# A change to a kernel

A Trainium2 kernel in raw Bass for eight cores. Each change is traced through the code before it is run; then its result is given, and at the end why.

## The reference

~~~python
import jax, jax.numpy as jnp
from jax import lax
import numpy as np
D_MODEL = 1024
BATCH = 8
SEQ = 4096
DEPTH = 2
D_MIX = D_MODEL
D_FOURIER = D_MIX // 2
F_GROUPS = 4
F_GROUP_DIM = D_FOURIER // F_GROUPS
D_GLA_V = D_MIX - D_FOURIER
GLA_HEADS = 4
DV_HEAD = D_GLA_V // GLA_HEADS
DK_HEAD = DV_HEAD // 2
D_GLA_K = GLA_HEADS * DK_HEAD
GATE_RANK = 16
GATE_LOGIT_NORMALIZER = 16.0
CHUNK = 64
D_FF = -(-8 * D_MODEL // (3 * 256)) * 256
EPS = 1e-6
IN_SIZES = (D_FOURIER, D_GLA_K, D_GLA_K, D_GLA_V, D_GLA_V, GATE_RANK, GATE_RANK)
IN_COLS = sum(IN_SIZES)
IN_OFFSETS = tuple(int(o) for o in np.cumsum(IN_SIZES)[:-1])
def rmsnorm(x, w):
    xf = x.astype(jnp.float32)
    y = xf * lax.rsqrt(jnp.mean(xf * xf, axis=-1, keepdims=True) + EPS)
    return (y * w.astype(jnp.float32)).astype(x.dtype)
def fourier_mix(u):
    b, s, _ = u.shape
    uf = u.astype(jnp.float32).reshape(b, s, F_GROUPS, F_GROUP_DIM)
    y = jnp.fft.fftn(uf, axes=(1, 3), norm="ortho").real
    return y.reshape(b, s, D_FOURIER).astype(u.dtype)
def gla_chunked(q, k, v, log_a):
    b, h, s, dk = q.shape
    dv = v.shape[-1]
    n = s // CHUNK
    q = q.reshape(b, h, n, CHUNK, dk)
    k = k.reshape(b, h, n, CHUNK, dk)
    v = v.reshape(b, h, n, CHUNK, dv)
    cum = jnp.cumsum(log_a.reshape(b, h, n, CHUNK, dk), axis=3)
    cum_last = cum[:, :, :, -1:, :]
    q_e = q * jnp.exp(cum)
    k_e = k * jnp.exp(-cum)
    k_end = k * jnp.exp(cum_last - cum)
    mask = jnp.tril(jnp.ones((CHUNK, CHUNK), dtype=bool))
    att = jnp.where(mask, jnp.einsum('bhnid,bhnjd->bhnij', q_e, k_e), 0.0)
    o_intra = jnp.einsum('bhnij,bhnjv->bhniv', att, v)
    chunk_state = jnp.einsum('bhnjd,bhnjv->bhndv', k_end, v)
    decay = jnp.exp(cum_last[:, :, :, 0, :])
    def step(state, inp):
        dec, cs = inp
        return state * dec[..., None] + cs, state
    init = jnp.zeros((b, h, dk, dv), q.dtype)
    _, prev = lax.scan(step, init, (jnp.moveaxis(decay, 2, 0), jnp.moveaxis(chunk_state, 2, 0)))
    prev = jnp.moveaxis(prev, 0, 2)
    o_inter = jnp.einsum('bhnid,bhndv->bhniv', q_e, prev)
    return (o_intra + o_inter).reshape(b, h, s, dv)
def gla_bidirectional(h_in, qp, kp, vp, gp, af, ab, w_af, b_af, w_ab, b_ab, w_onorm):
    b, s, _ = qp.shape
    dt = qp.dtype
    heads = lambda t, d: t.astype(jnp.float32).reshape(b, s, GLA_HEADS, d).transpose(0, 2, 1, 3)
    q = heads(qp, DK_HEAD) * (DK_HEAD ** -0.5)
    k = heads(kp, DK_HEAD)
    v = heads(vp, DV_HEAD)
    la_f = jax.nn.log_sigmoid((af @ w_af + b_af).astype(jnp.float32)) / GATE_LOGIT_NORMALIZER
    la_b = jax.nn.log_sigmoid((ab @ w_ab + b_ab).astype(jnp.float32)) / GATE_LOGIT_NORMALIZER
    la_f = heads(la_f, DK_HEAD)
    la_b = heads(la_b, DK_HEAD)
    o_fwd = gla_chunked(q, k, v, la_f)
    flip = lambda t: jnp.flip(t, axis=2)
    o_bwd = flip(gla_chunked(flip(q), flip(k), flip(v), flip(la_b)))
    o = (o_fwd + o_bwd).transpose(0, 2, 1, 3)
    o = rmsnorm(o, w_onorm)
    g = jax.nn.silu(gp.astype(jnp.float32)).reshape(b, s, GLA_HEADS, DV_HEAD)
    return (o * g).reshape(b, s, D_GLA_V).astype(dt)
def setup_inputs(seed: int = 0) -> dict:
    key = jax.random.key(seed)
    ks = jax.random.split(key, 16)
    nrm = lambda k, shape, scale: jax.random.normal(k, shape, jnp.float32) * scale
    gain = lambda k: 1.0 + 0.02 * jax.random.normal(k, (DEPTH, D_MODEL), jnp.float32)
    return {
        "x": jax.random.normal(ks[0], (BATCH, SEQ, D_MODEL), jnp.float32),
        "norm_mix_pre": gain(ks[1]),
        "w_in": nrm(ks[2], (DEPTH, D_MODEL, IN_COLS), D_MODEL ** -0.5),
        "w_alpha_fwd": nrm(ks[3], (DEPTH, GATE_RANK, D_GLA_K), GATE_RANK ** -0.5),
        "b_alpha_fwd": nrm(ks[4], (DEPTH, D_GLA_K), 0.1),
        "w_alpha_bwd": nrm(ks[5], (DEPTH, GATE_RANK, D_GLA_K), GATE_RANK ** -0.5),
        "b_alpha_bwd": nrm(ks[6], (DEPTH, D_GLA_K), 0.1),
        "gla_out_norm": 1.0 + 0.02 * jax.random.normal(ks[7], (DEPTH, DV_HEAD), jnp.float32),
        "w_out": nrm(ks[8], (DEPTH, D_MIX, D_MODEL), D_MIX ** -0.5),
        "norm_mix_post": gain(ks[9]),
        "norm_ffn_pre": gain(ks[10]),
        "w_ffn_gate": nrm(ks[11], (DEPTH, D_MODEL, D_FF), D_MODEL ** -0.5),
        "w_ffn_up": nrm(ks[12], (DEPTH, D_MODEL, D_FF), D_MODEL ** -0.5),
        "w_ffn_down": nrm(ks[13], (DEPTH, D_FF, D_MODEL), D_FF ** -0.5),
        "norm_ffn_post": gain(ks[14]),
    }
def reference(x, norm_mix_pre, w_in, w_alpha_fwd, b_alpha_fwd, w_alpha_bwd, b_alpha_bwd,
              gla_out_norm, w_out, norm_mix_post, norm_ffn_pre, w_ffn_gate, w_ffn_up,
              w_ffn_down, norm_ffn_post):
    for l in range(DEPTH):
        h = rmsnorm(x, norm_mix_pre[l])
        p = h @ w_in[l]
        fp, qp, kp, vp, gp, af, ab = jnp.split(p, IN_OFFSETS, axis=-1)
        y_f = fourier_mix(fp)
        y_g = gla_bidirectional(h, qp, kp, vp, gp, af, ab, w_alpha_fwd[l], b_alpha_fwd[l],
                                w_alpha_bwd[l], b_alpha_bwd[l], gla_out_norm[l])
        m = jnp.concatenate([y_f, y_g], axis=-1) @ w_out[l]
        x = x + rmsnorm(m, norm_mix_post[l])
        h2 = rmsnorm(x, norm_ffn_pre[l])
        f = (jax.nn.silu(h2 @ w_ffn_gate[l]) * (h2 @ w_ffn_up[l])) @ w_ffn_down[l]
        x = x + rmsnorm(f, norm_ffn_post[l])
    return x
~~~

## The kernel

This version passes the check below. Parts that the changes do not touch are left out, as marked.

~~~python
import numpy as np
import ml_dtypes
import concourse.bass as bass
import concourse.mybir as mybir
from concourse.bass_utils import run_bass_kernel_spmd
F32 = mybir.dt.float32
BF16 = mybir.dt.bfloat16
AF = mybir.ActivationFunctionType
ALU = mybir.AluOpType
S = 4096
D = 1024
NT = S // 128
DFF = 2816
NF = DFF // 128
INC = 2080
EPS = 1e-6
DEPTH = 2
NG = 2 * NT
ARENA_COLS = 52736
FOLD = [(0, 0), (0, 1), (1, 0), (1, 1), (2, 0), (2, 1), (3, 0), (3, 1)]
# ... lines 21 to 29 stand in the diff
        self.sem = nc.alloc_semaphore(name)
        self.table = {}
        self.plan = plan.get(name)
    def __call__(self, *key):
        self.n += self.step
        self.table[key] = self.n
# ... lines 36 to 41 left out
    def wait_ge(self, sig, *key):
        v = sig.at(*key)
        if self.met.get(sig.name, 0) < v:
            self.met[sig.name] = v
            self.e.wait_ge(sig.sem, v)
def emit(nc, plan):
    sigs = {}
    def sig(name, step=1):
        sigs[name] = Sig(nc, name, plan, step)
        return sigs[name]
    def dma_sigs(name, n):
        return [sig(name + str(i), 16) for i in range(n)]
# ... lines 54 to 63 left out
    w_out = dt_in("w_out", [DEPTH, D, D])
    norm_mix_post = dt_in("norm_mix_post", [DEPTH, D])
    norm_ffn_pre = dt_in("norm_ffn_pre", [DEPTH, D])
    w_gate = dt_in("w_ffn_gate", [DEPTH, D, DFF])
    w_up = dt_in("w_ffn_up", [DEPTH, D, DFF])
    w_down = dt_in("w_ffn_down", [DEPTH, DFF, D])
    norm_ffn_post = dt_in("norm_ffn_post", [DEPTH, D])
# ... lines 71 to 80 left out
    c_mask = dt_in("c_mask", [2, 128, 512])
# ... lines 82 to 88 stand in the diff
    k_d = scratch("k_d", [S, 256], BF16)
# ... lines 90 to 95 stand in the diff
    class Space:
        def __init__(self, lo, hi):
            self.p, self.hi = lo, hi
        def f32(self, cols, parts=128):
            a = self.p
            self.p += cols
            assert self.p <= self.hi, (self.p, self.hi)
            return arena[0:parts, a:a + cols]
        def bf16(self, cols, parts=128):
            a = self.p
            self.p += (cols + 1) // 2
            assert self.p <= self.hi, (self.p, self.hi)
            return arena[0:parts, a:self.p].bitcast(BF16)
        def ring(self, n, cols, dt=F32, parts=128):
            return [self.f32(cols, parts) if dt == F32 else self.bf16(cols, parts) for _ in range(n)]
    R1, R2, R3 = 1600, 17984, 26176
    sp = Space(0, R1)
    identb, onesb = sp.bf16(128), sp.bf16(128)
    nw = sp.f32(32)
    wpost = sp.f32(1024)
# ... lines 116 to 119 left out
    nwv = nw.rearrange("p (l k c) -> p l k c", l=2, k=2)
    sp = Space(R1, R2)
# ... lines 122 to 126 left out
    sp = Space(R2, ARENA_COLS)
# ... lines 128 to 143 left out
    YTs = arena[:, R2:R3].bitcast(BF16).rearrange("p (g s) -> p g s", g=4)
# ... lines 145 to 147 left out
    ygv = ygT.rearrange("p (h s) -> p h s", h=4)
    OTv = OT.rearrange("p (h s) -> p h s", h=4)
    sp = Space(R3, ARENA_COLS)
# ... lines 151 to 158 left out
    R_sg = sp.ring(3, 512, BF16)
    R_ex = sp.ring(2, 256)
    R_lap = sp.ring(3, 256, BF16)
    R_Ek = sp.ring(3, 256)
    R_ke = sp.ring(3, 256, BF16)
    R_EqT = sp.ring(5, 512, F32, 64)
    R_EkT = sp.ring(3, 512, F32, 64)
    R_qeT = sp.ring(6, 512, BF16, 64)
    R_keT = sp.ring(3, 512, BF16, 64)
    R_att = sp.ring(4, 512, BF16)
    R_prev = sp.ring(4, 512, BF16, 64)
    R_tmps = sp.ring(2, 512, F32, 64)
    R_osum = sp.ring(5, 512)
    R_sq = sp.ring(3, 512, BF16)
# ... lines 173 to 197 stand in the diff
        return psum[:, b0 * 512:(b0 + 2) * 512]
    def tok(n):
        return slice(n * 128, (n + 1) * 128)
    def ss_col(l, what, tl):
        c = l * 128 + {"a": 0, "d": 32, "e": 64, "f": 96}[what] + tl
# ... lines 203 to 209 left out
    s_hb = sig("dve_hb")
    s_phase = sig("phase_end")
    s_x = dma_sigs("x_in", 4)
    s_stage = dma_sigs("stage_in", 4)
    s_wact = sig("act_wcast")
    s_wdve = sig("dve_wcast")
# ... lines 216 to 221 left out
    s_tr = sig("pe_tr")
    s_hT = sig("act_hT")
    s_hTe = sig("dve_hT")
# ... lines 225 to 233 left out
    s_psF = sig("pe_wfold")
# ... lines 235 to 245 left out
    s_ex, s_lap, s_EqT, s_EkT, s_Ek = (sig("act_" + n) for n in ("ex", "lap", "EqT", "EkT", "Ek"))
# ... lines 247 to 262 stand in the diff
    s_u = sig("dve_u")
    s_down = sig("pe_down")
# ... lines 265 to 288 left out
    def x_of(l):
        return (x_in, xb_d) if l == 0 else (xb_d, y_out)
# ... lines 291 to 298 left out
    def pe_prog(e):
        w = Waits(e)
        def transposes(l, t, j):
            tp = bank[j % 2].bitcast(BF16)
# ... lines 303 to 317 left out
        for l in range(DEPTH):
            for j in range(4):
                transposes(l, 0, j)
            for t in range(8):
                u = t * 21
                hTv = a_hTv[t % 2]
# ... lines 324 to 335 left out
                if t == 0:
                    block(0)
                    w.wait_ge(s_mz, l)
                    def turn(c):
# ... lines 340 to 343 left out
                        tp = bank[c % 2].bitcast(BF16)
# ... lines 345 to 394 left out
            for u, (r, c, h) in enumerate(SEQ):
# ... lines 396 to 398 left out
                cs = slice(c * 128, (c + 1) * 128)
# ... lines 400 to 425 left out
            for s in range(-2, NG + 13):
# ... lines 427 to 466 left out
                if in_range(gi):
                    dr = gi // NT
# ... lines 469 to 473 left out
                    for h in range(4):
                        i = e.matmul(bank[2][0:64, tok(h)], lhsT=lap[:, h * 64:(h + 1) * 64], rhs=trd, start=True, stop=True)
                    i.then_inc(*s_pc(l, gi))
                gi = s
                if in_range(gi):
                    dr = gi // NT
                    w.wait_ge(s_laT[gi % 4], l, gi)
                    if gi >= 1:
# ... lines 482 to 560 stand in the diff
        def sumsq(l, what, tl, src, junk):
            col = ss_col(l, what, tl)
            e.activation(out=junk, in_=src, func=AF.Square, accum_out=col).then_inc(*s_sq(l, what, tl))
            w.wait_ge(s_sq, l, what, tl)
            e.activation(out=col, in_=col, func=AF.Sqrt, scale=1.0 / D, bias=EPS).then_inc(*s_rms(l, what, tl))
        w.wait_ge(s_ss0)
        w.wait_ge(s_const, 7)
        for l in range(DEPTH):
            def norm_a(t):
                for j in range(4):
                    w.wait_ge(s_x[j], l, t)
                    if t > 0:
                        w.wait_ge(s_tr, l, "a", t - 1, j)
                    sumsq(l, "a", t + 8 * j, a_xt[j], a_hb[j])
            def cast_in(bi):
                lo, hi = WBLK[bi]
                for kk, c in wblk_chunks(bi):
                    if kk % 2:
                        w.wait_ge(s_stage[kk % 4], l, "in", kk)
                        e.activation(out=winv[:, c, lo:hi], in_=a_stage[kk % 4][:, 0:hi - lo], func=AF.Copy, scale=nwv[:, l, 0, c:c + 1]).then_inc(*s_wact(l, "in", kk))
            def hT_a(t):
                for j in range(4):
                    w.wait_ge(s_tr, l, "a", t, j)
                    if t >= 2:
                        w.wait_ge(s_psA, l, (t - 2) * 21 + 20)
                    e.copy(out=a_hTv[t % 2][:, :, j * 128:(j + 1) * 128], in_=bank[j % 2].bitcast(BF16).rearrange("p (c t) -> p c t", c=8)).then_inc(*s_hT(l, t, j))
# ... lines 587 to 637 left out
            for s in range(-2, NG + 13):
# ... lines 639 to 648 left out
                if in_range(gi):
                    dr, n, tk = gi_of(gi)
                    if dr == 0:
                        w.wait_ge(s_po, l, gi)
                        e.copy(out=OTv[:, :, tk], in_=h4(bank[5 + gi % 2])).then_inc(*s_OT(l, gi))
# ... lines 654 to 659 left out
                if in_range(gi):
# ... lines 661 to 663 left out
                    e.copy(out=R_prev[(gi + 1) % 4], in_=state).then_inc(*s_prev(l, gi))
# ... lines 665 to 678 left out
                if in_range(gi):
# ... lines 680 to 682 left out
                    if gi >= 3:
# ... lines 684 to 746 stand in the diff
            col = ss_col(l, what, tl)
            w.wait_ge(s_rms, l, what, tl)
# ... lines 749 to 760 stand in the diff
                for j in range(4):
                    tl = t + 8 * j
                    col = rinv(l, "a", tl)
                    e.tensor_scalar(out=a_hb[j], in0=a_xt[j], scalar1=col, scalar2=None, op0=ALU.mult).then_inc(*s_hb(l, "a", tl))
            def cast_in(bi):
                lo, hi = WBLK[bi]
                for kk, c in wblk_chunks(bi):
                    if kk % 2 == 0:
                        w.wait_ge(s_stage[kk % 4], l, "in", kk)
                        e.tensor_scalar(out=winv[:, c, lo:hi], in0=a_stage[kk % 4][:, 0:hi - lo], scalar1=nwv[:, l, 0, c:c + 1], scalar2=None, op0=ALU.mult).then_inc(*s_wdve(l, "in", kk))
            def bfly(t, lo, hi):
# ... lines 772 to 774 left out
                B, N, A, R = slice(0, 252), slice(252, 256), slice(256, 512), slice(252, 512)
                add, sub = ALU.add, ALU.subtract
# ... lines 777 to 841 left out
            for s in range(-2, NG + 13):
                gi = s - 12
                if in_range(gi) and gi >= NT:
                    dr, n, tk = gi_of(gi)
                    t1 = R_t1[gi % 2]
# ... lines 847 to 850 left out
                    e.tensor_tensor(out=ygv[:, :, tk], in0=h4(t1), in1=h4(R_sg[gi % 3]), op=ALU.mult).then_inc(*s_yg(l, gi))
                gi = s - 9
                if in_range(gi) and gi >= NT:
# ... lines 854 to 858 left out
                    e.tensor_tensor(out=h4(R_osum[gi % 5]), in0=h4(bank[5 + gi % 2]), in1=OTv[:, :, tk], op=ALU.add).then_inc(*s_osum(l, gi))
                gi = s - 6
                if in_range(gi):
# ... lines 862 to 869 left out
                    e.tensor_tensor(out=tmps, in0=state, in1=bank[4][0:64, :], op=ALU.add).then_inc(*s_tmps(l, gi))
# ... lines 871 to 873 left out
                    e.tensor_tensor(out=att, in0=bank[3], in1=mask[:, dr * 512:(dr + 1) * 512], op=ALU.mult).then_inc(*s_att(l, gi))
# ... lines 875 to 878 left out
                    e.tensor_tensor(out=h4(state), in0=h4(tmps), in1=h4(EqT)[:, :, dcol:dcol + 1].to_broadcast([64, 4, 128]), op=ALU.mult).then_inc(*s_state(l, gi))
                gi = s - 4
                if in_range(gi):
                    w.wait_ge(s_EqT, l, gi)
                    w.wait_ge(s_lqk[gi % 4], l, gi, "kt")
                    if gi >= 6:
# ... lines 885 to 923 stand in the diff
                    w.wait_ge(s_up, l, n)
# ... lines 925 to 942 stand in the diff
        for l in range(DEPTH):
            e.memset(YB[:, :, 0, 252:256], 0.0)
# ... lines 945 to 950 stand in the diff
                    e.dma_start(out=qT_d[h].rearrange("d (j t p) -> d j t p", j=4, t=8)[:, :, t, :], in_=qsv[(h % 2) * 64:(h % 2) * 64 + 64, h // 2, :].rearrange("p (j q) -> p j q", j=4)).then_inc(*s_oq(l, t, h))
# ... lines 952 to 961 left out
                    e.dma_start(out=sgT_d[h].rearrange("d (j t p) -> d j t p", j=4, t=8)[:, :, t, :], in_=sgv[:, h, :].rearrange("p (j q) -> p j q", j=4)).then_inc(*s_osg(l, t, h))
# ... lines 963 to 968 stand in the diff
            phase_end(e, w, "pool", l, "B")
            e.dma_start(out=walpha[0:16, 0:256], in_=w_af[l]).then_inc(*s_wal(l, 0))
            e.dma_start(out=walpha[0:16, 256:512], in_=w_ab[l]).then_inc(*s_wal(l, 1))
# ... lines 972 to 977 stand in the diff
                        w.wait_ge(s_state, l, gi - 1)
# ... lines 979 to 983 left out
                if in_range(gi):
# ... lines 985 to 988 left out
                    e.tensor_tensor(out=R_keT[gi % 3], in0=R_kT[gi % 4], in1=R_EkT[gi % 3], op=ALU.mult).then_inc(*s_keT(l, gi))
                    w.wait_ge(s_Ek, l, gi)
                    if gi >= 3:
                        w.wait_ge(s_pk, l, gi - 3)
# ... lines 993 to 1009 stand in the diff
            e.dma_start(out=aT_d[a, 16:17, :], in_=c_ones[0:32, :].rearrange("(o a) b -> o (a b)", o=1)).then_inc(*s_ones(a))
        n = 0
        e.dma_start(out=identb, in_=c_ident).then_inc(*s_const(0))
# ... lines 1013 to 1015 left out
        for l in range(DEPTH):
            e.dma_start(out=nwv[:, l, 0, :], in_=norm_mix_pre[l].rearrange("(c p) -> p c", p=128), allow_slow_non_contiguous=True).then_inc(*s_const(2 + 3 * l))
            e.dma_start(out=nwv[:, l, 1, :], in_=norm_ffn_pre[l].rearrange("(c p) -> p c", p=128), allow_slow_non_contiguous=True).then_inc(*s_const(3 + 3 * l))
            e.dma_start(out=wonorm[:, l:l + 1], in_=gla_on[l].rearrange("(p o) -> p o", o=1), allow_slow_non_contiguous=True).then_inc(*s_const(4 + 3 * l))
        for l in range(DEPTH):
            x_src, x_fin = x_of(l)
            e.dma_start(out=mz, in_=c_mz).then_inc(*s_mz(l))
            def load_x(t):
                for j in range(4):
                    tl = t + 8 * j
                    if t > 0:
                        w.wait_ge(s_hb, l, "a", tl - 1)
                    e.dma_start(out=a_xt[j], in_=x_src[tok(tl), :]).then_inc(*s_x[j](l, t))
            def load_w(bi):
                lo, hi = WBLK[bi]
                for kk, c in wblk_chunks(bi):
                    if kk >= 4:
                        w.wait_ge(s_wact if kk % 2 else s_wdve, l, "in", kk - 4)
                    e.dma_start(out=a_stage[kk % 4][:, 0:hi - lo], in_=w_in[l, c * 128:(c + 1) * 128, lo:hi]).then_inc(*s_stage[kk % 4](l, "in", kk))
# ... lines 1035 to 1052 left out
            phase_end(e, w, "sp", l, "A")
            for h in range(2):
# ... lines 1055 to 1060 stand in the diff
                gi = s + 2
# ... lines 1062 to 1083 left out
                if in_range(gi) and gi >= NT:
                    dr, n, tk = gi_of(gi)
                    if gi - 3 >= NT:
# ... lines 1087 to 1145 stand in the diff
        block.vector(dve_prog)
        block.gpsimd(pool_prog)
        block.sync(sp_prog)
    return {n: s.table for n, s in sigs.items()}
# ... lines 1150 to 1154 left out
def _consts():
# ... lines 1156 to 1161 left out
    fw = np.zeros((128, 4, 512))
# ... lines 1163 to 1177 left out
    N = S
    nrm = 1.0 / np.sqrt(N * 128.0)
    c["c_alt"] = (np.where(i % 2, -nrm, nrm)[:, None] * np.ones((1, 2))).astype(np.float32).astype(bf)
    def waves(n, k):
        ph = 2 * np.pi * np.mod(np.arange(n, dtype=np.float64)[:, None] * k[None, :], N) / N
# ... lines 1183 to 1211 left out
~~~

## The check

Each version is built for the chip and then run in the instruction-level simulator with its race detector on. The run must end, and the outputs must be finite and agree with the reference within bounds. A version can fail by a data race, a semaphore race, a deadlock, NaN or inf, wrong values, a read of memory that it has not written, or a refusal by the build. The simulator fills memory that was never written with NaN and refuses most reads of bytes that still belong to an earlier tile.

## Change 1, to the kernel above

~~~diff
--- before.py
+++ after.py
@@ -21,9 +21,7 @@
 FOLD_G = [(0, 1, 2), (0, 1, 2, 3), (0, 1), (2, 3)]
 WORDER = [1, 0, 2, 3, 4]
 WBLK = [(0, 512), (512, 1024), (1024, 1536), (1536, 2048), (2048, 2080)]
-FBLK = [(0, 6), (6, 12), (12, 17), (17, 22)]
-FOF = [bi for bi, (a, b) in enumerate(FBLK) for _ in range(a, b)]
-PRE_G, PRE_U = (6, 7), (0, 1, 2)
+NP = NF // 2
 class Sig:
     def __init__(self, nc, name, plan, step=1):
         self.name, self.step, self.n = name, step, 0
@@ -82,7 +80,6 @@
     y_out = nc.dram_tensor("y", [S, D], F32, kind="ExternalOutput").ap()
     def scratch(name, shape, dt):
         return nc.dram_tensor(name, shape, dt, kind="Internal").ap()
-    xa_d = scratch("xa_d", [S, D], F32)
     xb_d = scratch("xb_d", [S, D], F32)
     qT_d = scratch("qT_d", [4, 64, S], BF16)
     kT_d = scratch("kT_d", [4, 64, S], BF16)
@@ -90,6 +87,8 @@
     v_d = scratch("v_d", [S, 512], BF16)
     sgT_d = scratch("sgT_d", [4, 128, S], BF16)
     aT_d = scratch("aT_d", [2, 17, S], BF16)
+    yt_d = scratch("yt_d", [4, 128, S], BF16)
+    gu_d = scratch("gu_d", [NP, 128, 2, 8, 256], BF16)
     arena = nc.alloc_sbuf_tensor("arena", [128, ARENA_COLS], F32)
     psum = nc.alloc_psum_tensor("psum", [128, 4096], F32)
     bank = [psum[:, b * 512:(b + 1) * 512] for b in range(8)]
@@ -173,25 +172,23 @@
     R_rstd = sp.ring(3, 512)
     R_t1 = sp.ring(2, 512)
     state = sp.f32(512, parts=64)
-    E_WG, E_WU, E_TR, E_WD = R1, R1 + 11264, R1 + 22528, 39488
-    wgv = arena[:, E_WG:E_WG + 11264].bitcast(BF16).rearrange("p (c n) -> p c n", c=8)
-    wuv = arena[:, E_WU:E_WU + 11264].bitcast(BF16).rearrange("p (c n) -> p c n", c=8)
-    wdv = arena[:, E_WD:E_WD + 11264].bitcast(BF16).rearrange("p (c n) -> p c n", c=NF)
-    sp = Space(R3, E_WD)
+    sp = Space(R1 + 8192, R2)
+    guv = [b.rearrange("p (u c n) -> p u c n", u=2, c=8) for b in sp.ring(3, 2 * 8 * 256, BF16)]
+    ytg = sp.bf16(4 * 512).rearrange("p (c s) -> p c s", c=4)
+    xs = [sp.f32(1024)]
+    sp = Space(R2, ARENA_COLS)
     woutv = sp.bf16(8 * 1024).rearrange("p (c n) -> p c n", c=8)
-    d_stage = sp.ring(4, 1024)
-    d_xt = sp.ring(3, 1024)
-    d_t1 = sp.ring(2, 1024)
-    fw = Space(E_WD + 11264, ARENA_COLS).bf16(4 * 512).rearrange("p (g c) -> p g c", g=4)
-    sp = Space(E_TR, E_WD)
+    fwt = sp.bf16(4 * 512)
+    fw = fwt.rearrange("p (g c) -> p g c", g=4)
+    wdv = sp.bf16(NF * 1024).rearrange("p (c n) -> p c n", c=NF)
     uTv = sp.bf16(NF * 512).rearrange("p (f t) -> p f t", f=NF)
-    e_hTv = sp.bf16(8 * 512).rearrange("p (c t) -> p c t", c=8)
-    e_xn = sp.ring(2, 1024)
-    e_xr = sp.ring(2, 1024)
-    e_hb = sp.ring(4, 1024, BF16)
-    e_sg = sp.ring(2, 512, BF16)
-    e_t1 = sp.f32(1024)
-    e_stage = Space(E_WD + 11264, ARENA_COLS).ring(2, 768)
+    hTv = sp.bf16(8 * 512).rearrange("p (c t) -> p c t", c=8)
+    xs += sp.ring(6, 1024) + [fwt.bitcast(F32)]
+    r_t1 = sp.f32(1024)
+    r_hb = sp.ring(2, 1024, BF16)
+    r_sg = sp.ring(2, 512, BF16)
+    r_junk = sp.bf16(1024)
+    wpost_f = sp.f32(1024)
     def h4(ap):
         return ap.rearrange("p (h t) -> p h t", h=4)
     def pair(b0):
@@ -247,16 +244,18 @@
     s_prev, s_OT, s_osq, s_ln, s_rstd = (sig("act_" + n) for n in ("prev", "OT", "osq", "oln", "orstd"))
     s_qe, s_tmps, s_att, s_state, s_osum, s_t1, s_yg = (sig("dve_" + n) for n in ("qe", "tmps", "attm", "state", "osum", "t1", "yg"))
     s_keT, s_ke, s_st0, s_pv0 = (sig("pool_" + n) for n in ("keT", "ke", "state0", "prev0"))
-    s_wpost = sig("wpost_in", 16)
+    s_wpd, s_wpf = sig("wpost_mix_in", 16), sig("wpost_ffn_in", 16)
     s_wd = sig("wdown_in", 16)
-    s_wgu = sig("wgu_pre_in", 16)
-    s_xd = dma_sigs("xd_in", 3)
-    s_xo = dma_sigs("x_out", 3)
+    s_gc = sig("gu_cast", 16)
+    s_gu = dma_sigs("gu_in", 3)
+    s_yts = sig("spectrum_stored", 16)
+    s_ytg = sig("ytg_in", 16)
+    s_wo = sig("wout_in", 16)
+    s_xd = dma_sigs("xd_in", 8)
+    s_xo = dma_sigs("x_out", 8)
     s_psD = sig("pe_outproj")
     s_rt1 = sig("dve_resid_t1")
     s_rx = sig("dve_resid_x")
-    s_xn = dma_sigs("xn_in", 2)
-    s_xr = dma_sigs("xr_in", 2)
     s_gate = sig("pe_gate")
     s_up = sig("pe_up")
     s_silu = sig("act_silu")
@@ -482,79 +481,95 @@
                         w.wait_ge(s_ex, l, gi - 1)
                     e.matmul(bank[0][:, 0:256], lhsT=R_aT[gi % 4], rhs=walpha[:, dr * 256:(dr + 1) * 256], start=True, stop=True).then_inc(*s_pl(l, gi))
             phase_end(e, w, "pe", l, "C")
-            w.wait_ge(s_wact, l, "out", 3)
-            w.wait_ge(s_wdve, l, "out", 2)
+            w.wait_ge(s_wo, l, 7)
             w.wait_ge(s_fw, l)
             for u, (j, hf) in enumerate(FOLD):
                 gs = FOLD_G[j]
                 for g in gs:
                     i = e.matmul(bank[u], lhsT=fw[:, g, j * 128:(j + 1) * 128], rhs=woutv[:, g, hf * 512:(hf + 1) * 512], start=g == gs[0], stop=g == gs[-1])
                 i.then_inc(*s_psF(l, u))
-            w.wait_ge(s_wact, l, "out", 7)
-            w.wait_ge(s_wdve, l, "out", 6)
             w.wait_ge(s_wp_act, l, 6)
             w.wait_ge(s_wp_dve, l, 7)
-            for tl in range(NT):
-                b0 = (tl % 3) * 2
-                if tl >= 3:
-                    w.wait_ge(s_rt1, l, "d", tl - 3)
+            def outproj(g, j):
+                tl = g * 4 + j
+                if j >= 2:
+                    w.wait_ge(s_rt1, l, "d", tl - 2)
+                elif g > 0:
+                    w.wait_ge(s_u, l, (g - 1) * NF + 20 + j)
+                w.wait_ge(s_ytg, l, g)
                 for hf in range(2):
                     hs = slice(hf * 512, (hf + 1) * 512)
                     for c in range(8):
-                        src = ygv[:, c - 4, tok(tl)] if c >= 4 else YTs[:, c, tok(tl)]
-                        i = e.matmul(bank[b0 + hf], lhsT=src, rhs=woutv[:, c, hs], start=c == 0, stop=c == 7)
+                        src = ygv[:, c - 4, tok(tl)] if c >= 4 else ytg[:, c, tok(j)]
+                        i = e.matmul(bank[(j % 2) * 2 + hf], lhsT=src, rhs=woutv[:, c, hs], start=c == 0, stop=c == 7)
                 i.then_inc(*s_psD(l, tl))
-            phase_end(e, w, "pe", l, "D")
-            def tr_e(g):
-                tp = bank[7].bitcast(BF16)
-                for j in range(4):
-                    w.wait_ge(s_hb, l, "e", g * 4 + j)
-                    if j > 0:
-                        w.wait_ge(s_hTe, l, g, j - 1)
-                    elif g > 1:
-                        w.wait_ge(s_rt1, l, "f", (g - 1) * 4 - 1)
-                    for c in range(8):
-                        i = e.transpose(out=tp[:, c * 128:(c + 1) * 128], in_=e_hb[j][:, c * 128:(c + 1) * 128], identity=identb)
-                    i.then_inc(*s_tr(l, "e", g, j))
-            tr_e(0)
-            w.wait_ge(s_wgu, l, 4)
-            w.wait_ge(s_wd, l, NF - 1)
+            def turn_h(g, j):
+                tl = g * 4 + j
+                b = (4, 5, 0, 2)[j]
+                tp = bank[b].bitcast(BF16)
+                if j >= 2:
+                    w.wait_ge(s_rt1, l, "d", tl)
+                elif g > 0:
+                    w.wait_ge(s_rt1, l, "f", tl - 4 - j)
+                w.wait_ge(s_hb, l, "e", tl)
+                for c in range(8):
+                    i = e.transpose(out=tp[:, c * 128:(c + 1) * 128], in_=r_hb[j % 2][:, c * 128:(c + 1) * 128], identity=identb)
+                i.then_inc(*s_tr(l, "e", g, j))
+            def down(g, j):
+                tl = g * 4 + j
+                b0 = 4 + (j % 2) * 2
+                if tl >= 2:
+                    w.wait_ge(s_rt1, l, "f", tl - 2)
+                if j == 2 and g + 1 < 8:
+                    w.wait_ge(s_hTe, l, g + 1, 1)
+                for hf in range(2):
+                    for f in range(NF):
+                        i = e.matmul(bank[b0 + hf], lhsT=uTv[:, f, j * 128:(j + 1) * 128], rhs=wdv[:, f, hf * 512:(hf + 1) * 512], start=f == 0, stop=f == NF - 1)
+                i.then_inc(*s_down(l, tl))
+            for j in range(4):
+                outproj(0, j)
+            for j in range(4):
+                turn_h(0, j)
             for g in range(8):
                 w.wait_ge(s_hTe, l, g, 3)
                 for f in range(NF):
-                    if g == 0:
-                        w.wait_ge(s_wact, l, "ffn", FOF[f])
-                        w.wait_ge(s_wdve, l, "ffn", FOF[f])
                     pg, pu = bank[(f % 2) * 2], bank[1 + (f % 2) * 2]
                     n = g * NF + f
-                    if n >= 2:
+                    pr = g * NP + f // 2
+                    wv, fs = guv[pr % 3], slice((f % 2) * 128, (f % 2) * 128 + 128)
+                    w.wait_ge(s_gu[pr % 3], l, pr)
+                    if f >= 2:
                         w.wait_ge(s_silu, l, n - 2)
                     for c in range(8):
-                        i = e.matmul(pg, lhsT=wgv[:, c, f * 128:(f + 1) * 128], rhs=e_hTv[:, c, :], start=c == 0, stop=c == 7)
+                        i = e.matmul(pg, lhsT=wv[:, 0, c, fs], rhs=hTv[:, c, :], start=c == 0, stop=c == 7)
                     i.then_inc(*s_gate(l, n))
-                    if n >= 2:
+                    if f >= 2:
                         w.wait_ge(s_u, l, n - 2)
                     for c in range(8):
-                        i = e.matmul(pu, lhsT=wuv[:, c, f * 128:(f + 1) * 128], rhs=e_hTv[:, c, :], start=c == 0, stop=c == 7)
+                        i = e.matmul(pu, lhsT=wv[:, 1, c, fs], rhs=hTv[:, c, :], start=c == 0, stop=c == 7)
                     i.then_inc(*s_up(l, n))
-                if g + 1 < 8:
-                    tr_e(g + 1)
+                nxt = g + 1 < 8
+                if nxt:
+                    outproj(g + 1, 0)
+                    outproj(g + 1, 1)
                 w.wait_ge(s_u, l, g * NF + NF - 1)
-                for j in range(4):
-                    tl = g * 4 + j
-                    b0 = 4 + (tl % 2) * 2
-                    if tl >= 2:
-                        w.wait_ge(s_rt1, l, "f", tl - 2)
-                    if j == 1 and g + 1 < 8:
-                        w.wait_ge(s_hTe, l, g + 1, 3)
-                    for hf in range(2):
-                        for f in range(NF):
-                            i = e.matmul(bank[b0 + hf], lhsT=uTv[:, f, j * 128:(j + 1) * 128], rhs=wdv[:, f, hf * 512:(hf + 1) * 512], start=f == 0, stop=f == NF - 1)
-                    i.then_inc(*s_down(l, tl))
-            phase_end(e, w, "pe", l, "E")
+                w.wait_ge(s_wd, l, NF - 1)
+                down(g, 0)
+                if nxt:
+                    outproj(g + 1, 2)
+                    outproj(g + 1, 3)
+                    turn_h(g + 1, 0)
+                    turn_h(g + 1, 1)
+                down(g, 1)
+                down(g, 2)
+                if nxt:
+                    turn_h(g + 1, 2)
+                    turn_h(g + 1, 3)
+                down(g, 3)
+            phase_end(e, w, "pe", l, "D")
     def phase_end(e, w, who, l, ph):
         e.drain().then_inc(*s_phase(l, ph, who))
-        n = (l * 5 + "ABCDE".index(ph) + 1) * 5
+        n = (l * 4 + "ABCD".index(ph) + 1) * 5
         e.wait_ge(s_phase.sem, n)
     def act_prog(e):
         w = Waits(e)
@@ -684,63 +699,50 @@
                         w.wait_ge(s_pc, l, gi - 3)
                     e.activation(out=R_lap[gi % 3], in_=R_ex[gi % 2], func=AF.Ln, bias=1.0, scale=1.0).then_inc(*s_lap(l, gi))
             phase_end(e, w, "act", l, "C")
-            for c in range(1, 8, 2):
-                w.wait_ge(s_stage[c % 4], l, "out", c)
-                e.copy(out=woutv[:, c, :], in_=d_stage[c % 4]).then_inc(*s_wact(l, "out", c))
             w.wait_ge(s_psF, l, 7)
             for u in range(0, 8, 2):
                 j, hf = FOLD[u]
                 e.copy(out=woutv[:, j, hf * 512:(hf + 1) * 512], in_=bank[u]).then_inc(*s_wp_act(l, u))
-            for tl in range(NT):
+            def sq_mix(g, j):
+                tl = g * 4 + j
                 w.wait_ge(s_psD, l, tl)
-                if tl >= 2:
-                    w.wait_ge(s_rx, l, "d", tl - 2)
-                sumsq(l, "d", tl, pair((tl % 3) * 2), d_t1[tl % 2])
-            phase_end(e, w, "act", l, "D")
-            def cast_ffn(bi):
-                fa, fb = FBLK[bi]
-                for kk, wv, c in ffn_chunks(bi):
-                    if kk % 2:
-                        w.wait_ge(s_stage[kk % 2], l, "ffn", kk)
-                        i = e.copy(out=wv[:, c, fa * 128:fb * 128], in_=e_stage[kk % 2][:, 0:(fb - fa) * 128])
-                        i.then_inc(*s_wact(l, "fk", kk))
-                s_wact.table[(l, "ffn", bi)] = s_wact.n
-            def norm_e(g, j):
+                sumsq(l, "d", tl, pair((j % 2) * 2), r_junk)
+            def sq_x(g, j):
                 tl = g * 4 + j
-                w.wait_ge(s_xn[tl % 2], l, tl)
-                if g > 0:
-                    w.wait_ge(s_tr, l, "e", g - 1, j)
-                sumsq(l, "e", tl, e_xn[tl % 2], e_hb[j])
-            cast_ffn(0)
+                w.wait_ge(s_rx, l, "d", tl)
+                sumsq(l, "e", tl, xs[tl % 8], r_junk)
+            def sq_down(g, j):
+                tl = g * 4 + j
+                w.wait_ge(s_down, l, tl)
+                sumsq(l, "f", tl, pair(4 + (j % 2) * 2), r_junk)
             for j in range(4):
-                norm_e(0, j)
+                sq_mix(0, j)
+                if j:
+                    sq_x(0, j - 1)
+            sq_x(0, 3)
             for g in range(8):
                 for f in range(NF):
                     n = g * NF + f
                     w.wait_ge(s_gate, l, n)
                     if n >= 2:
                         w.wait_ge(s_u, l, n - 2)
-                    e.activation(out=e_sg[f % 2], in_=bank[(f % 2) * 2], func=AF.Silu).then_inc(*s_silu(l, n))
-                    if g == 0 and f in (0, 5, 11):
-                        cast_ffn({0: 1, 5: 2, 11: 3}[f])
-                    if g + 1 < 8 and f in (3, 8, 13, 18):
-                        norm_e(g + 1, (f - 3) // 5)
-                for j in range(4):
-                    tl = g * 4 + j
-                    w.wait_ge(s_down, l, tl)
-                    if tl >= 1:
-                        w.wait_ge(s_rx, l, "f", tl - 1)
-                    sumsq(l, "f", tl, pair(4 + (tl % 2) * 2), e_t1)
-            phase_end(e, w, "act", l, "E")
-    def ffn_chunks(bi):
-        n = 0
-        for b in range(4):
-            for wv, skip in ((wgv, PRE_G), (wuv, PRE_U)):
-                for c in range(8):
-                    if c not in skip:
-                        if b == bi:
-                            yield n, wv, c
-                        n += 1
+                    e.activation(out=r_sg[f % 2], in_=bank[(f % 2) * 2], func=AF.Silu).then_inc(*s_silu(l, n))
+                nxt = g + 1 < 8
+                if nxt:
+                    sq_mix(g + 1, 0)
+                    sq_mix(g + 1, 1)
+                    sq_x(g + 1, 0)
+                    sq_x(g + 1, 1)
+                sq_down(g, 0)
+                if nxt:
+                    sq_mix(g + 1, 2)
+                    sq_mix(g + 1, 3)
+                    sq_x(g + 1, 2)
+                    sq_x(g + 1, 3)
+                sq_down(g, 1)
+                sq_down(g, 2)
+                sq_down(g, 3)
+            phase_end(e, w, "act", l, "D")
     def dve_prog(e):
         w = Waits(e)
         def rinv(l, what, tl):
@@ -749,12 +751,11 @@
             e.reciprocal(out=col, in_=col).then_inc(*s_rinv(l, what, tl))
             w.wait_ge(s_rinv, l, what, tl)
             return col
-        def resid(l, what, tl, m, xt, t1):
+        def resid(l, what, tl, m, wp):
             col = rinv(l, what, tl)
-            w.wait_ge(s_wpost, l, what)
-            e.scalar_tensor_tensor(out=t1, in0=m, scalar=col, in1=wpost, op0=ALU.mult, op1=ALU.mult).then_inc(*s_rt1(l, what, tl))
+            e.scalar_tensor_tensor(out=r_t1, in0=m, scalar=col, in1=wp, op0=ALU.mult, op1=ALU.mult).then_inc(*s_rt1(l, what, tl))
             w.wait_ge(s_rt1, l, what, tl)
-            return e.tensor_tensor(out=xt, in0=xt, in1=t1, op=ALU.add).then_inc(*s_rx(l, what, tl))
+            e.tensor_tensor(out=xs[tl % 8], in0=xs[tl % 8], in1=r_t1, op=ALU.add).then_inc(*s_rx(l, what, tl))
         w.wait_ge(s_const, 7)
         for l in range(DEPTH):
             def norm_a(t):
@@ -885,39 +886,42 @@
                         w.wait_ge(s_po, l, gi - 6)
                     e.tensor_tensor(out=R_qeT[gi % 6], in0=R_qT[gi % 4], in1=R_EqT[gi % 5], op=ALU.mult).then_inc(*s_qe(l, gi))
             phase_end(e, w, "dve", l, "C")
-            for c in range(0, 8, 2):
-                w.wait_ge(s_stage[c % 4], l, "out", c)
-                e.tensor_copy(out=woutv[:, c, :], in_=d_stage[c % 4]).then_inc(*s_wdve(l, "out", c))
             w.wait_ge(s_psF, l, 7)
             for u in range(1, 8, 2):
                 j, hf = FOLD[u]
                 e.tensor_copy(out=woutv[:, j, hf * 512:(hf + 1) * 512], in_=bank[u]).then_inc(*s_wp_dve(l, u))
-            for tl in range(NT):
-                w.wait_ge(s_xd[tl % 3], l, tl)
-                resid(l, "d", tl, pair((tl % 3) * 2), d_xt[tl % 3], d_t1[tl % 2])
-            phase_end(e, w, "dve", l, "D")
-            def cast_ffn(bi):
-                fa, fb = FBLK[bi]
-                for kk, wv, c in ffn_chunks(bi):
-                    if kk % 2 == 0:
-                        w.wait_ge(s_stage[kk % 2], l, "ffn", kk)
-                        e.tensor_copy(out=wv[:, c, fa * 128:fb * 128], in_=e_stage[kk % 2][:, 0:(fb - fa) * 128]).then_inc(*s_wdve(l, "fk", kk))
-                s_wdve.table[(l, "ffn", bi)] = s_wdve.n
-            def norm_e(g, j):
+            w.wait_ge(s_wpd, l)
+            w.wait_ge(s_wpf, l)
+            def add_mix(g, j):
+                tl = g * 4 + j
+                w.wait_ge(s_xd[tl % 8], l, tl)
+                resid(l, "d", tl, pair((j % 2) * 2), wpost)
+            def norm_x(g, j):
                 tl = g * 4 + j
                 col = rinv(l, "e", tl)
-                e.tensor_scalar(out=e_hb[j], in0=e_xn[tl % 2], scalar1=col, scalar2=None, op0=ALU.mult).then_inc(*s_hb(l, "e", tl))
-            def hT_e(g):
-                for j in range(4):
-                    w.wait_ge(s_tr, l, "e", g, j)
-                    if g > 0:
-                        w.wait_ge(s_up, l, (g - 1) * NF + NF - 1)
-                    e.tensor_tensor(out=e_hTv[:, :, j * 128:(j + 1) * 128], in0=bank[7].bitcast(BF16).rearrange("p (c t) -> p c t", c=8),
-                                    in1=nwv[:, l, 1, :].unsqueeze(2).to_broadcast([128, 8, 128]), op=ALU.mult).then_inc(*s_hTe(l, g, j))
-            cast_ffn(0)
-            for j in range(4):
-                norm_e(0, j)
-            hT_e(0)
+                if tl >= 2:
+                    w.wait_ge(s_tr, l, "e", (tl - 2) // 4, (tl - 2) % 4)
+                e.tensor_scalar(out=r_hb[j % 2], in0=xs[tl % 8], scalar1=col, scalar2=None, op0=ALU.mult).then_inc(*s_hb(l, "e", tl))
+            def put_h(g, j):
+                w.wait_ge(s_tr, l, "e", g, j)
+                if g > 0:
+                    w.wait_ge(s_up, l, (g - 1) * NF + NF - 1)
+                e.tensor_tensor(out=hTv[:, :, j * 128:(j + 1) * 128], in0=bank[(4, 5, 0, 2)[j]].bitcast(BF16).rearrange("p (c t) -> p c t", c=8),
+                                in1=nwv[:, l, 1, :].unsqueeze(2).to_broadcast([128, 8, 128]), op=ALU.mult).then_inc(*s_hTe(l, g, j))
+            def add_down(g, j):
+                resid(l, "f", g * 4 + j, pair(4 + (j % 2) * 2), wpost_f)
+            add_mix(0, 0)
+            add_mix(0, 1)
+            norm_x(0, 0)
+            add_mix(0, 2)
+            norm_x(0, 1)
+            put_h(0, 0)
+            add_mix(0, 3)
+            put_h(0, 1)
+            norm_x(0, 2)
+            norm_x(0, 3)
+            put_h(0, 2)
+            put_h(0, 3)
             for g in range(8):
                 for f in range(NF):
                     n = g * NF + f
@@ -925,18 +929,28 @@
                     w.wait_ge(s_silu, l, n)
                     if g > 0:
                         w.wait_ge(s_down, l, g * 4 - 1)
-                    e.tensor_tensor(out=uTv[:, f, :], in0=bank[1 + (f % 2) * 2], in1=e_sg[f % 2], op=ALU.mult).then_inc(*s_u(l, n))
-                    if g == 0 and f in (0, 5, 11):
-                        cast_ffn({0: 1, 5: 2, 11: 3}[f])
-                    if g + 1 < 8 and f in (3, 8, 13, 18):
-                        norm_e(g + 1, (f - 3) // 5)
-                if g + 1 < 8:
-                    hT_e(g + 1)
-                for j in range(4):
-                    tl = g * 4 + j
-                    w.wait_ge(s_xr[tl % 2], l, tl)
-                    resid(l, "f", tl, pair(4 + (tl % 2) * 2), e_xr[tl % 2], e_t1)
-            phase_end(e, w, "dve", l, "E")
+                    e.tensor_tensor(out=uTv[:, f, :], in0=bank[1 + (f % 2) * 2], in1=r_sg[f % 2], op=ALU.mult).then_inc(*s_u(l, n))
+                nxt = g + 1 < 8
+                if nxt:
+                    add_mix(g + 1, 0)
+                    add_mix(g + 1, 1)
+                    norm_x(g + 1, 0)
+                    norm_x(g + 1, 1)
+                add_down(g, 0)
+                if nxt:
+                    add_mix(g + 1, 2)
+                    add_mix(g + 1, 3)
+                    put_h(g + 1, 0)
+                    put_h(g + 1, 1)
+                    norm_x(g + 1, 2)
+                    norm_x(g + 1, 3)
+                add_down(g, 1)
+                if nxt:
+                    put_h(g + 1, 2)
+                    put_h(g + 1, 3)
+                add_down(g, 2)
+                add_down(g, 3)
+            phase_end(e, w, "dve", l, "D")
     def pool_prog(e):
         w = Waits(e)
         e.memset(ss_all, 0.0).then_inc(*s_ss0())
@@ -945,6 +959,8 @@
             e.memset(y0n, 0.0).then_inc(*s_yb0(l))
             for t in range(8):
                 u = t * 21
+                for n, src in enumerate((w_gate, w_up)):
+                    e.dma_start(out=gu_d[:, :, n, t, :].rearrange("f p n -> p f n"), in_=src[l, t * 128:(t + 1) * 128, :].rearrange("p (f n) -> p f n", f=NP)).then_inc(*s_gc(l, t, n))
                 w.wait_ge(s_pA_dve, l, u)
                 w.wait_ge(s_pA_act, l, u + 1)
                 for h in range(4):
@@ -963,6 +979,7 @@
                 w.wait_ge(s_pA_dve, l, u + 20)
                 for a in range(2):
                     e.dma_start(out=aT_d[a, 0:16, :].rearrange("r (j t p) -> r j t p", j=4, t=8)[:, :, t, :], in_=ast[a * 16:(a + 1) * 16, :].rearrange("p (j q) -> p j q", j=4)).then_inc(*s_oa(l, t, a))
+            w.wait_ge(s_gc, l, 7, 1)
             for sg, key in ((s_oq, (l, 7, 3)), (s_ok, (l, 7, 3)), (s_okt, (l, 7)), (s_ov, (l, 7)), (s_osg, (l, 7, 3)), (s_oa, (l, 7, 1))):
                 w.wait_ge(sg, *key)
             phase_end(e, w, "pool", l, "A")
@@ -972,6 +989,10 @@
             e.dma_start(out=walpha[16:17, 0:256], in_=b_af[l:l + 1, :]).then_inc(*s_wal(l, 2))
             e.dma_start(out=walpha[16:17, 256:512], in_=b_ab[l:l + 1, :]).then_inc(*s_wal(l, 3))
             for s in range(-2, NG + 13):
+                if s == 12:
+                    w.wait_ge(s_yts, l, 3)
+                    for c in range(8):
+                        e.dma_start(out=woutv[:, c, :], in_=w_out[l, c * 128:(c + 1) * 128, :]).then_inc(*s_wo(l, c))
                 gi = s - 6
                 if in_range(gi) and gi % NT == 0:
                     if gi > 0:
@@ -993,17 +1014,32 @@
                     e.tensor_tensor(out=R_ke[gi % 3], in0=R_kt[gi % 4], in1=R_Ek[gi % 3], op=ALU.mult).then_inc(*s_ke(l, gi))
             w.wait_ge(s_wal, l, 3)
             phase_end(e, w, "pool", l, "C")
+            x_src, x_fin = x_of(l)
+            def load_group(g):
+                if g > 0:
+                    w.wait_ge(s_psD, l, g * 4 - 1)
+                e.dma_start(out=ytg, in_=yt_d[:, :, g * 512:(g + 1) * 512].rearrange("c p s -> p c s")).then_inc(*s_ytg(l, g))
+                for j in range(4):
+                    tl = g * 4 + j
+                    if tl >= 8:
+                        w.wait_ge(s_xo[tl % 8], l, tl - 8)
+                    if tl == 7:
+                        w.wait_ge(s_psF, l, 7)
+                    e.dma_start(out=xs[tl % 8], in_=x_src[tok(tl), :]).then_inc(*s_xd[tl % 8](l, tl))
+            load_group(0)
             for c in range(NF):
                 e.dma_start(out=wdv[:, c, :], in_=w_down[l, c * 128:(c + 1) * 128, :]).then_inc(*s_wd(l, c))
-            n = 0
-            for wv, src, cs in ((wgv, w_gate, PRE_G), (wuv, w_up, PRE_U)):
-                for c in cs:
-                    e.dma_start(out=wv[:, c, :], in_=src[l, c * 128:(c + 1) * 128, :]).then_inc(*s_wgu(l, n))
-                    n += 1
+            for g in range(8):
+                if g + 1 < 8:
+                    load_group(g + 1)
+                for j in range(4):
+                    tl = g * 4 + j
+                    w.wait_ge(s_rx, l, "f", tl)
+                    e.dma_start(out=x_fin[tok(tl), :], in_=xs[tl % 8]).then_inc(*s_xo[tl % 8](l, tl))
+            for tl in range(NT - 8, NT):
+                w.wait_ge(s_xo[tl % 8], l, tl)
             w.wait_ge(s_wd, l, NF - 1)
-            w.wait_ge(s_wgu, l, 4)
             phase_end(e, w, "pool", l, "D")
-            phase_end(e, w, "pool", l, "E")
     def sp_prog(e):
         w = Waits(e)
         for a in range(2):
@@ -1055,6 +1091,8 @@
                 for ab in range(2):
                     e.dma_start(out=m1v[ab][:, :, h * 512:(h + 1) * 512], in_=c_dft1[ab, :, h * 512:(h + 1) * 512].rearrange("(t p) k -> p t k", p=128)).then_inc(*s_m1[h](l, ab))
             phase_end(e, w, "sp", l, "B")
+            for c in range(4):
+                e.dma_start(out=yt_d[c], in_=YTs[:, c, :]).then_inc(*s_yts(l, c))
             e.dma_start(out=tri.rearrange("p (a t) -> p a t", a=2), in_=c_tri.rearrange("a p t -> p a t")).then_inc(*s_cC(l, 0))
             e.dma_start(out=mask.rearrange("p (a t) -> p a t", a=2), in_=c_mask.rearrange("a p t -> p a t")).then_inc(*s_cC(l, 1))
             for s in range(-2, NG + 13):
@@ -1087,59 +1125,15 @@
                         w.wait_ge(s_yg, l, gi - 3)
                     e.dma_start(out=h4(R_sg[gi % 3]), in_=sgT_d[:, :, tk].rearrange("h d t -> d h t")).then_inc(*s_lsg[gi % 3](l, gi))
             phase_end(e, w, "sp", l, "C")
-            e.dma_start(out=wpost, in_=norm_mix_post[l:l + 1, :].to_broadcast([128, 1024])).then_inc(*s_wpost(l, "d"))
             e.dma_start(out=fw, in_=c_fw).then_inc(*s_fw(l))
-            for c in range(8):
-                if c >= 4:
-                    w.wait_ge(s_wact if c % 2 else s_wdve, l, "out", c - 4)
-                e.dma_start(out=d_stage[c % 4], in_=w_out[l, c * 128:(c + 1) * 128, :]).then_inc(*s_stage[c % 4](l, "out", c))
-            def load_xd(tl):
-                if tl >= 3:
-                    w.wait_ge(s_xo[tl % 3], l, "d", tl - 3)
-                e.dma_start(out=d_xt[tl % 3], in_=x_src[tok(tl), :]).then_inc(*s_xd[tl % 3](l, tl))
-            load_xd(0)
-            load_xd(1)
-            for tl in range(NT):
-                w.wait_ge(s_rx, l, "d", tl)
-                e.dma_start(out=xa_d[tok(tl), :], in_=d_xt[tl % 3]).then_inc(*s_xo[tl % 3](l, "d", tl))
-                if tl + 2 < NT:
-                    load_xd(tl + 2)
-            for tl in range(NT - 3, NT):
-                w.wait_ge(s_xo[tl % 3], l, "d", tl)
+            e.dma_start(out=wpost, in_=norm_mix_post[l:l + 1, :].to_broadcast([128, 1024])).then_inc(*s_wpd(l))
+            e.dma_start(out=wpost_f, in_=norm_ffn_post[l:l + 1, :].to_broadcast([128, 1024])).then_inc(*s_wpf(l))
+            w.wait_ge(s_gc, l, 7, 1)
+            for pr in range(8 * NP):
+                if pr >= 3:
+                    w.wait_ge(s_up, l, (pr - 3) * 2 + 1)
+                e.dma_start(out=guv[pr % 3], in_=gu_d[pr % NP]).then_inc(*s_gu[pr % 3](l, pr))
             phase_end(e, w, "sp", l, "D")
-            e.dma_start(out=wpost, in_=norm_ffn_post[l:l + 1, :].to_broadcast([128, 1024])).then_inc(*s_wpost(l, "f"))
-            def load_ffn(bi):
-                fa, fb = FBLK[bi]
-                for kk, wv, c in ffn_chunks(bi):
-                    if kk >= 2:
-                        w.wait_ge(s_wact if kk % 2 else s_wdve, l, "fk", kk - 2)
-                    src = w_gate if kk in GATE_KK else w_up
-                    e.dma_start(out=e_stage[kk % 2][:, 0:(fb - fa) * 128], in_=src[l, c * 128:(c + 1) * 128, fa * 128:fb * 128]).then_inc(*s_stage[kk % 2](l, "ffn", kk))
-            def load_xn(g, j):
-                tl = g * 4 + j
-                if tl >= 2:
-                    w.wait_ge(s_hb, l, "e", tl - 2)
-                e.dma_start(out=e_xn[tl % 2], in_=xa_d[tok(tl), :]).then_inc(*s_xn[tl % 2](l, tl))
-            load_ffn(0)
-            for j in range(4):
-                load_xn(0, j)
-            for g in range(8):
-                for f in range(NF):
-                    if g == 0 and f in (0, 5, 11):
-                        load_ffn({0: 1, 5: 2, 11: 3}[f])
-                    if g + 1 < 8 and f in (3, 8, 13, 18):
-                        load_xn(g + 1, (f - 3) // 5)
-                for j in range(4):
-                    tl = g * 4 + j
-                    if tl >= 2:
-                        w.wait_ge(s_xo[tl % 2], l, "f", tl - 2)
-                    e.dma_start(out=e_xr[tl % 2], in_=xa_d[tok(tl), :]).then_inc(*s_xr[tl % 2](l, tl))
-                    w.wait_ge(s_rx, l, "f", tl)
-                    e.dma_start(out=x_fin[tok(tl), :], in_=e_xr[tl % 2]).then_inc(*s_xo[tl % 2](l, "f", tl))
-            for tl in range(NT - 2, NT):
-                w.wait_ge(s_xo[tl % 2], l, "f", tl)
-            phase_end(e, w, "sp", l, "E")
-    GATE_KK = {b * 11 + i for b in range(4) for i in range(8 - len(PRE_G))}
     with nc.Block() as block:
         block.tensor(pe_prog)
         block.scalar(act_prog)
~~~

### Trace

1. Hunks in order.
- Constants: `FBLK`, `FOF`, `PRE_G`, `PRE_U` go; `NP = NF // 2` = 11 arrives.
- DRAM: `xa_d` goes; `yt_d` and `gu_d` [11,128,2,8,256] arrive.
- SBUF: phases D and E are laid out again as one phase D: `guv` (3 slots), `ytg`, `xs` (8), `woutv`, `fwt`, `wdv`, `uTv`, `hTv`, `r_*`, `wpost_f`.
- Semaphores: `s_gc`, `s_gu`, `s_yts`, `s_ytg`, `s_wo`, `s_wpd`, `s_wpf` arrive; `s_xd` and `s_xo` get 8 each.
- PE: `outproj`, `turn_h`, `down` interleaved; `phase_end` counts four phases.
- ACT and DVE: matching `sq_*`, `add_*`, `norm_x`, `put_h`.
- Pool: weight casts in phase A, `woutv` in phase C, x loads and stores in phase D.
- SP: `yt_d` stores, `guv` ring.

2. Space. From R1+8192 = 9792: `guv` 3×2048 = 6144, `ytg` 1024, `xs[0]` 1024, ending at 17984 = R2 exactly. In bytes 8192×4 = 32768, all used; the assert is `<=`. From R2: `woutv` to 22080, `fwt` to 23104, `wdv` 11264 to 34368, `uTv` 5632 to 40000, `hTv` to 42048, six `xs` to 48192, `r_t1` to 49216, `r_hb` to 50240, `r_sg` to 50752, `r_junk` to 51264, `wpost_f` to 52288. The limit is 52736, so 448 columns (1792 bytes) remain.

3. Does the low block hit live `ygT`? Its allocation line is left out. The removed preload wrote `wgv` chunks 6, 7 (from R1+8448) and `wuv` 0 to 2 while phase D still read `ygv`, which fits `ygT` in R1..R1+8192. OT lies dead above it after phase C.

4. `woutv` (17984..22080) lies on YTs, and Pool loads it inside phase C. YTs is final after phase B. SP issues four stores on `s_yts`; Pool at `s == 12` does `w.wait_ge(s_yts, l, 3)`, 64 per layer, the full total, so no partial completion can meet it. The printed phase C buffers start at R3. PE waits `s_wo` (l,7), again the full total. These loads cast F32 to BF16 from the Pool queue, as the Trainium skill's DMA page requires (casts are SWDGE only). `fw` and `wdv`, also on YTs, are written only after the phase C barrier.

5. `gu_d`: destination `[:, :, n, t, :]` is [11,128,256], turned to p f n; source [128,(11 256)] matches. It also casts, on Pool. SP waits `s_gc` (l,7,1), the 16th of 16 DMAs. `gu_d[pr % NP]` [128,2,8,256] fits `guv`. Ring: load 3 waits `s_up` for n=1, the last read of pair 0; load 87 waits n=169, the end of pair 84. PE indexes `pr = g * NP + f // 2`, 0..87, and waits each slot's own semaphore. The layer 1 rewrite follows the phase D barrier, when PE has consumed every load.

6. `xs` slots. tl=0..7 load without a store wait; tl=7 aliases `fwt` and waits `s_psF` (l,7), the last read of `fw`, which itself follows `s_fw`. tl=8 waits `s_xo[0]` of tl=0. Is that store issued earlier on Pool? Trip g=0 stores 0..3; trip g=1 calls `load_group(2)`, needing exactly those. Trip g=6 loads 28..31, needing stores 20..23 from trip 5. It holds. The tail waits the last eight stores, so layer 1 reads a complete `xb_d`.

7. `ytg` has one slot. `load_group(g)` waits `s_psD` (g*4-1), the last outproj of the previous group, and each such outproj had waited the previous `s_ytg`. So increments of two loads on that semaphore never mix.

8. PSUM, prologue. The fold uses banks 0..7; PE waits `s_wp_act` 6 and `s_wp_dve` 7 before outproj. Outproj j=2 (banks 0,1) waits rt1 "d" 0; j=3 waits 1. `turn_h` 0 and 1 use drained banks 4 and 5; j=2 in bank 0 waits rt1 "d" 2, j=3 in bank 2 waits rt1 "d" 3. The first gate waits `s_hTe` (0,3).

9. PSUM, middle trip g=3. outproj(4,0) takes banks 0,1 after `s_u` 3*22+20 (f=20 used them, and DVE had waited silu); j=1 after f=21. down(3,0), banks 4,5, waits rt1 "f" 10, whose tile used them. turn_h(4,0): tl=16, waits rt1 "f" 12; turn_h(4,1): tl-4-j = 17-5 = 12, the right tile for bank 5. down(3,2) reuses 4,5 after rt1 "f" 12 and `s_hTe` (4,1). turn_h(4,2) and (4,3) wait rt1 "d" 18 and 19. down(3,3) waits rt1 "f" 13. Next gates at f=0,1 skip the silu wait, yet `s_hTe` (4,3) covers `put_h` on banks 0 and 2, and rt1 "d" 18, 19 cover banks 1 and 3. Two readers of one bank (ACT then DVE) are separated by the `s_rms` wait.

10. Does the interleave cycle? DVE: add_mix 0,1; norm 0,1; add_down 0; add_mix 2,3; put_h 0,1; norm 2,3; add_down 1; put_h 2,3; add_down 2,3. PE: outproj 0,1; down 0; outproj 2,3; turn 0,1; down 1,2; turn 2,3; down 3. ACT: mix 0,1; x 0,1; down 0; mix 2,3; x 2,3; down 1,2,3. add_mix 2 needs outproj 2, which needs rt1 "d" of j=0: earlier. put_h 0 needs turn 0, which needs rt1 "f" of j=0: earlier. put_h 2 needs turn 2 after down 2, which needs `s_hTe` j=1: earlier. down 3 needs rt1 "f" of j=1: earlier. Prologue: put_h(0,0) needs PE past outproj 3, which needs rt1 "d" 1: done. Trip g=7 drops the `nxt` parts on all three engines alike. No cycle.

11. Shared scratch. `r_hb[j % 2]` waits `s_tr` of tl-2. `hTv` rewrite waits `s_up` of the group's last f. `uTv` rewrite waits `s_down` g*4-1. `r_junk` is ACT only, with `s_sq` waited each time. `r_t1` has one slot: the write for the next tile follows the previous add's read on DVE, with no `s_rx` wait. In between stands `rinv`, whose reciprocal is queued after the add and is waited through `s_rinv`, so the read is over.

12. Barrier. `phase_end` expects (l*4+k+1)*5; the printed D calls are one per engine, every E call is gone. The values of `s_rt1`, `s_rx`, `s_rms` follow each engine's program order, so mixed "d"/"e"/"f" keys stay consistent.

13. Operands. `put_h` has one PSUM input; `scalar_tensor_tensor` has PSUM m and SBUF `wp`. SP moves no casting data in the printed new DMAs. `wpost` and `wpost_f` arrive under `s_wpd` and `s_wpf`, waited before use. Column `nwv` still scales `hTv`, the fold is unchanged, and x stays in fp32, so values should hold. Left-out lines could still name a removed symbol; that is not judged.

14. No fault was found. The riskiest new access is Pool's `woutv` load over YTs during phase C, closed by `w.wait_ge(s_yts, l, 3)`; next are banks 4 and 5 shared by `turn_h` and `down`, closed by `s_hTe` (g+1,1) and rt1 "f". The single `r_t1` is the leftover doubt. The forecast is a pass.

Verdict before the run: it passes the check (chance of passing: 85 in 100).

### Result

The version produced NaN or inf.

~~~text
NonfiniteError: arena has 73 nan elements, 0.11138916015625%
~~~

## Trying a fix

The message counts 73 NaN elements in `arena`; as 0.11138916015625% they belong to a read of 65536 elements, 128 x 512, the shape of `hTv[:, c, :]` in the gate and up matmuls. The change names the new buffer `hTv` in `emit`, but `pe_prog` already assigns `hTv = a_hTv[t % 2]` in phase A. The name is therefore local to all of `pe_prog`: after t = 7 it stays `a_hTv[1]`. `put_h` in `dve_prog` writes the new buffer while PE reads phase A's place, since reused. Likely fp32 bytes lie there, and some of their 16-bit halves read as bf16 NaN. The waits on `s_hTe` guard the other buffer. A repair has to make both engines name one tile. The removed, unshadowed name `e_hTv` at its definition, `put_h` and both matmuls does so and leaves phase A alone.

~~~diff
--- before.py
+++ after.py
@@ -183,5 +183,5 @@
     wdv = sp.bf16(NF * 1024).rearrange("p (c n) -> p c n", c=NF)
     uTv = sp.bf16(NF * 512).rearrange("p (f t) -> p f t", f=NF)
-    hTv = sp.bf16(8 * 512).rearrange("p (c t) -> p c t", c=8)
+    e_hTv = sp.bf16(8 * 512).rearrange("p (c t) -> p c t", c=8)
     xs += sp.ring(6, 1024) + [fwt.bitcast(F32)]
     r_t1 = sp.f32(1024)
@@ -542,10 +542,10 @@
                         w.wait_ge(s_silu, l, n - 2)
                     for c in range(8):
-                        i = e.matmul(pg, lhsT=wv[:, 0, c, fs], rhs=hTv[:, c, :], start=c == 0, stop=c == 7)
+                        i = e.matmul(pg, lhsT=wv[:, 0, c, fs], rhs=e_hTv[:, c, :], start=c == 0, stop=c == 7)
                     i.then_inc(*s_gate(l, n))
                     if f >= 2:
                         w.wait_ge(s_u, l, n - 2)
                     for c in range(8):
-                        i = e.matmul(pu, lhsT=wv[:, 1, c, fs], rhs=hTv[:, c, :], start=c == 0, stop=c == 7)
+                        i = e.matmul(pu, lhsT=wv[:, 1, c, fs], rhs=e_hTv[:, c, :], start=c == 0, stop=c == 7)
                     i.then_inc(*s_up(l, n))
                 nxt = g + 1 < 8
@@ -907,5 +907,5 @@
                 if g > 0:
                     w.wait_ge(s_up, l, (g - 1) * NF + NF - 1)
-                e.tensor_tensor(out=hTv[:, :, j * 128:(j + 1) * 128], in0=bank[(4, 5, 0, 2)[j]].bitcast(BF16).rearrange("p (c t) -> p c t", c=8),
+                e.tensor_tensor(out=e_hTv[:, :, j * 128:(j + 1) * 128], in0=bank[(4, 5, 0, 2)[j]].bitcast(BF16).rearrange("p (c t) -> p c t", c=8),
                                 in1=nwv[:, l, 1, :].unsqueeze(2).to_broadcast([128, 8, 128]), op=ALU.mult).then_inc(*s_hTe(l, g, j))
             def add_down(g, j):
~~~

PE now reads the four quarters that `put_h` wrote, after `s_hTe` (g,3), and the next rewrite waits for the last `s_up` of the group. Space, semaphore counts and program order stay the same, so no deadlock is added. The remaining risk is a fault that the early NaN hid, such as a race report on `r_t1` or `xs`, or another name shadowed in a left-out line. The printed orderings hold, so a pass is likely. Chance of passing: 86 in 100.

The patched version passed the check.

The run confirms that the collision of names was the fault: with one name for writer and reader the check passes. The patch cures it, adds no wait and gives up no part of the change. That the place of `a_hTv[1]` was "since reused", and likely by fp32 bytes, is a guess at left-out lines. The printed lines show no second place to mend. The patched version was not run on a chip.

## Why change 1 failed

Python's scope rule decides the case: a name assigned anywhere in a function is local to all of that function, so an outer buffer of the same name cannot be reached there. The kernel before the change had the same assignment in the phase A loop and was protected by its separate name for the later buffer. On a chip the code would make the matmuls multiply by stale bytes, so the outputs would be wrong there too.

The trace in hindsight. Step 1 listed `hTv` among the new buffers without asking where that name was already in use. Step 11 closed "`hTv` rewrite waits `s_up`", and step 13 said "`nwv` still scales `hTv`". Both assumed that PE and DVE meant the same buffer. Step 13's conclusion that "values should hold" and step 14's "No fault was found" were therefore false.

Searching each program function for an assignment to each new name would have settled it. So would asking why the removed line called the buffer `e_hTv`.

Step 8's "The first gate waits `s_hTe` (0,3)" is true, but it orders a write that this gate does not read. Step 14 therefore ranked the wrong access as the riskiest. The space sums of step 2 recount correctly. The single `r_t1`, step 14's leftover doubt, is unaltered in the patched version, which passed with the race detector on.

To carry over. When a change adds or renames a shared buffer that nested Python program functions use, check each function that uses the new name for an assignment to it. A name bound earlier there silently redirects the access, while every semaphore still balances.
